# A change to a kernel

A Trainium2 kernel in raw Bass. Each change is traced through the code before it is run; then its result is given, and at the end why.

## The inputs

From the reference program:

~~~python
D_MODEL = 1024
BATCH = 1
SEQ = 256
DEPTH = 2
HEAD_DIM = 128
ROT_DIM = HEAD_DIM // 4
ROPE_THETA = 500000.0
DIL_PAIRS = ((128, 1), (512, 4), (2048, 16))
N_GROUPS = len(DIL_PAIRS)
A_HEADS = D_MODEL // HEAD_DIM
A_WIDTH = A_HEADS * HEAD_DIM
A_QKV = N_GROUPS * A_WIDTH
B_HEADS = D_MODEL // HEAD_DIM
B_KEY = 128
B_VAL = 128
B_WIDTH = B_HEADS * B_VAL
CHUNK = 64
MEM_LEN = 256
MEM_HEADS = 4
MEM_WIDTH = MEM_HEADS * HEAD_DIM
MIX_WIDTH = A_WIDTH + MEM_WIDTH
IN_A = 3 * A_QKV + MEM_WIDTH + MIX_WIDTH
IN_B = 3 * B_HEADS * B_KEY + MEM_WIDTH + MIX_WIDTH
N_A_LAYERS = (DEPTH + 1) // 2
N_B_LAYERS = DEPTH // 2
EPS = 1e-6
ATTN_SCALE = 1.0 / math.sqrt(HEAD_DIM)
DEPTH_2 = 4
N_MIXERS = 3
N_GLA = (DEPTH_2 + 2) // 3
N_MLA = (DEPTH_2 + 1) // 3
N_CONV = DEPTH_2 // 3
ALPHA = (2 * DEPTH_2) ** 0.25
BETA = (8 * DEPTH_2) ** -0.25
LN_EPS = 1e-5
RMS_EPS = 1e-6
PLE_DIM = 256
D_FF = 4 * D_MODEL
MAX_OFFSET = 4096
GLA_HEADS = 4
GLA_DK = D_MODEL // 2 // GLA_HEADS
def setup_inputs(seed=0):
    out = dict(first_inputs(seed))
    for name, value in second_inputs(seed + 1).items():
        if name != "x":
            out[name + "_2"] = value
    return out
def setup_inputs(seed=0):
    import zlib
    import numpy as np
    out = dict(_drawn_inputs(seed))
    spreads = {}
    factors = {'q_gain_a': 8.0,
     'k_gain_a': 8.0,
     'o_gain_b': 2.83,
     'mem_norm_gain': 8.0,
     'mem_q_gain': 8.0,
     'mem_k_gain': 8.0,
     'gla_w_gate_up_2': 2.683,
     'gla_b_gate_2': 7.918,
     'gla_norm_g_2': 8.0,
     'mla_q_norm_2': 8.0,
     'mla_kv_norm_2': 8.0}
    for name, (base, spread) in spreads.items():
        noise = np.random.default_rng([zlib.crc32(name.encode()), seed]).standard_normal(out[name].shape)
        drawn = base * np.exp(spread * noise) if base else spread * noise
        out[name] = __import__('jax').numpy.asarray(drawn.astype(out[name].dtype))
    for name, factor in factors.items():
        out[name] = (out[name] * factor).astype(out[name].dtype)
    return out
~~~

## The kernel

This version passes the check below. Parts that the changes do not touch are left out, as marked.

~~~python
from contextlib import ExitStack
import numpy as np
import concourse.bass as bass
from concourse import mybir
F32 = mybir.dt.float32
F32R = mybir.dt.float32r
BF16 = mybir.dt.bfloat16
U8 = mybir.dt.uint8
I32 = mybir.dt.int32
ALU = mybir.AluOpType
ACT = mybir.ActivationFunctionType
AX_X = mybir.AxisListType.X
P = 128
S = 256
D = 1024
DH = 128
H2 = S // P
UNIT = 2048
RING = 4
AHEAD = 3
LO_AHEAD = 2
EPS = 1e-6
LN_EPS = 1e-5
ALPHA = 8.0 ** 0.25
SCALE = DH ** -0.5
MLA_SCALE = 192.0 ** -0.5
# ... lines 27 to 32 left out
def plan():
    steps, units = [], []
    n = {"p": 0, "pd": 0, "q": 0, "t": 0, "ts": 0, "L": 0, "quad": 0, "src": 0, "second": 0, "vtok": 0, "qk": 0, "gla": 0}
    heads = []
    pipe = []
    def add(step, **f):
        steps.append((step, f))
# ... lines 40 to 58 left out
    def turn_first():
# ... lines 60 to 64 left out
    def drain():
        while waiting or pipe:
            slot(waiting.pop(0) if waiting else None)
    hold = [False]
    behind, posts, due = [], [], []
    def unit(step, what, ahead=True, **f):
        units.append(what)
        m = len(units) - 1
        add(step, n=m, ahead=ahead and not hold[0], **f)
        if hold[0]:
            behind.append(lambda: add("ahead", n=m, on="sv"))
    def release():
        while due:
            due.pop(0)()
        while behind:
            behind.pop(0)()
        due.extend(posts)
        posts.clear()
    late = []
# ... lines 84 to 86 left out
    def pieces(w, col, tag, src="X", feature_major=False, **f):
        g = n["p"]
        n["p"] += 1
        def one(u, ahead=True, between=()):
            f = dict(g=g, u=u, src=src, fm=feature_major)
            unit("proj", (w, "P", u, col), ahead=ahead, banks=(0,) if between else (0, 1), **f)
            if between:
                while between:
                    between.pop(0)()
                add("proj", n=len(units) - 1, ahead=False, banks=(1,), **f)
        def scalar_post():
            scaled = "mem" if src == "M" or w[0] == "w_mem_kv" else "x" if w[0] == "w_in_a" else None
            fields = dict(g=g, tag=tag, src_n=n["src"], heads=len(heads), quad=n["quad"], qk=n["qk"], scaled=scaled, **f)
            n["qk"] += tag == "qk"
            n["pd"] = g + 1
            add("post", on="sv" if tag != "qk" else "s", **fields)
            return fields
        def vector_post(fields):
# ... lines 105 to 113 stand in the diff
        else:
# ... lines 115 to 127 stand in the diff
    def cover_of(w, col, tag, **f):
        g, one, scalar_post, _ = pieces(w, col, tag, **f)
        def last():
            one(1)
            if hold[0]:
                posts.append(scalar_post)
            else:
                scalar_post()
        return g, [lambda: one(0), last]
    def turn(src, h, c, dst, k, pre="tsrc", late=False, a=0, later=0):
        add("turn", src=src, h=h, c=c, dst=dst, k=k, t=n["t"], ts=n["ts"], pre=pre, src_n=n["src"] + later, a=a,
            second=n["second"], q=n["q"], late=late)
        n["t"] += 1
        n["ts"] += 1
        n["src"] += pre == "tsrc"
    def turn_x(src="x", dst="X", pre="tsrc"):
        for h, c in ((0, 0), (0, 1), (1, 0), (1, 1)):
            turn(src, h, c, dst, 4 * c, pre=pre, late=h == c == 1)
    def begin_output(w, rows, src="Y"):
# ... lines 147 to 161 stand in the diff
            before_tail()
        tail(2)
        return g
    def layer_norm(g, early):
# ... lines 166 to 182 left out
    def quad(kind, vg, j0=0, **f):
# ... lines 184 to 225 left out
    g, one, tail = begin_output(("w_out_a", 0), 1536)
# ... lines 227 to 229 left out
    one(0, first=True)
# ... lines 231 to 242 left out
    def turn_tok():
        turn_x("tok", "X")
    project(("w_mem_kv", 1), 0, "qk", gain=1, rot=False, dst="k", before_vector=turn_tok)
    project(("w_in_b", 0), 3072, "qk", gain=0, rot=False, dst="q")
    quad("mem", vg, par=2, g=3)
# ... lines 248 to 254 stand in the diff
            while at and at[0] <= l:
                at.pop(0)
                cover.pop(0)()
            hold[0] = False
            add("lev", kind=kind, hg=hg, l=l, L=L + l, heads=len(heads), gq=gq, pp=pp)
# ... lines 260 to 264 left out
        add("levend", kind=kind, hg=hg, L=L + 8, pp=pp)
        add("oscan", kind=kind, hg=hg, L=L + 9, vg=n["vtok"], j=n["gla"], pp=pp)
        n["gla"] += kind == "gla"
    wb = ("w_in_b", 0)
    project(wb, 2048, "vtok", c=0)
# ... lines 270 to 324 stand in the diff
    def mla():
        project(("mla_w_in", 0), 0, "lat")
        g = n["p"]
# ... lines 328 to 361 left out
        late.extend(lambda h=h: turn("y", h, 1, "Y", 4, pre="o_evac", a=len(heads), late=True) for h in range(H2))
# ... lines 363 to 405 left out
        layer_norm(q, early=True)
# ... lines 407 to 426 left out
        src_n = n["src"]
# ... lines 428 to 470 left out
    for i, (name, kind, u, col) in enumerate(units):
# ... lines 472 to 528 left out
        self.sem, self.count = sem, 0
        self.at = None
    def own(self):
        self.count += 1
        self.at = (self.sem, self.count)
    def other(self, sem, value):
        self.at = (sem, value)
def build(nc, a, steps, units, heads, totals):
    NU = len(units)
    with ExitStack() as ctx:
        def sb(name, shape, dt=F32):
            return ctx.enter_context(nc.sbuf_tensor(name, shape, dt))
        def sem(name):
            return ctx.enter_context(nc.semaphore(name))
        raw = sb("raw", [P, RING, UNIT])
# ... lines 544 to 553 left out
        st = sb("st", [P, 96])
# ... lines 555 to 557 left out
        PP = [ctx.enter_context(nc.psum_tensor(f"project{b}", [P, 512], F32)) for b in range(2)]
        PQ = [ctx.enter_context(nc.psum_tensor(f"output{b}", [P, 512], F32)) for b in range(4)]
        PT = [ctx.enter_context(nc.psum_tensor(f"turn{b}", [P, 512], F32)) for b in range(2)]
        def ar(kib, floats):
            o = int(kib * K)
            return arena[:, o:o + floats]
        def grp(ap, **k):
            return ap.rearrange("p (a b) -> p a b", **k)
        yA = grp(ar(0, 3072), a=2)
# ... lines 567 to 578 left out
        kFB, GB, DB, qFB, ATB = ar(16, 1024), ar(20, 1024), ar(24, 1024), ar(42, 1024), ar(36, 1536)
        ZB = [ar(28, 1024), ar(32, 1024)]
        levelm = ar(46, 512).bitcast(U8).rearrange("p (l s) -> p l s", l=16)
        gainsB = grp(ar(48, 384), a=3)
        glaG = grp(ar(49.5, 512), a=2)
        zmaskB = ar(51.5, 128).bitcast(BF16)
        lng, lnb = ar(0, 1024), ar(4, 1024)
        QE, KE = [ar(0, 1024), ar(8, 1024)], [ar(4, 1024), ar(12, 1024)]
        yG = grp(ar(0, 2048), a=2)
        gsG = [grp(ar(16, 1024), a=2), grp(ar(20, 1024), a=2)]
        qFG, kFG, GG, DG, ATG = ar(24, 1024), ar(28, 1024), ar(32, 1024), ar(36, 1024), ar(40, 1536)
# ... lines 590 to 603 left out
        pp, ple_t, ptok = grp(ar(16, 2048), a=2), grp(ar(24, 1024), a=2), grp(ar(28, 512), a=2)
        small = ar(9, 18)
        posM, tabM = ar(8, 256), [ar(x, 256) for x in range(3)]
        raw_in = [sem(f"raw_in{s}") for s in range(RING)]
        hi_done, lo_pool, lo_dve = sem("hi_done"), sem("lo_pool"), sem("lo_vector")
        unit_begun = sem("unit_begun")
        p_done = [sem(f"p_done{b}") for b in range(2)]
        p_evac = [sem(f"p_evac{b}") for b in range(2)]
        q_done, q_evac = sem("q_done"), sem("q_evac")
        t_done, t_hi = sem("t_done"), sem("t_hi")
        t_evac = [sem(f"t_evac{b}") for b in range(2)]
        tsrc = sem("tsrc")
        sq_ready, qk_ready = sem("sq_ready"), sem("qk_ready")
        s_done, m_ready, p_ready = sem("s_done"), sem("m_ready"), sem("p_ready")
# ... lines 618 to 623 stand in the diff
        relu_ready, hsq_ready, hhi_ready, hlo_ready = (sem(x) for x in ("relu_ready", "hsq_ready", "hhi_ready", "hlo_ready"))
        glr_done, glr_ready = sem("glr_done"), sem("glr_ready")
        glr_hi, glr_lo = sem("glr_hi"), sem("glr_lo")
        consts_in, p_in, ln_in, gla_in = (sem(x) for x in ("consts_in", "p_in", "ln_in", "gla_in"))
        ident_in, sums_ready, scales_ready = (sem(x) for x in ("ident_in", "sums_ready", "scales_ready"))
        x_in, gain_x_in, gain_m_in, a_in, b_in, mla_in, pos_in = (sem(x) for x in ("x_in", "gain_x_in", "gain_m_in", "a_in", "b_in", "mla_in", "pos_in"))
        mem_in = [sem(f"mem_in{h}") for h in range(H2)]
        conv_hi, conv_lo = sem("conv_hi"), sem("conv_lo")
        act_own, dve_own = sem("scalar_own"), sem("vector_own")
        out_done = sem("out_done")
# ... lines 634 to 638 left out
        def gate_buffer(f, b):
            gh = f.get("gh", 0)
# ... lines 641 to 650 left out
            return ((0, 0), (0, 1), (1, 1), (1, 0)) if hd["kind"] == "mem" else ((0, 0), (0, 1), (1, 1))
        def one_sided(g, l):
# ... lines 653 to 658 stand in the diff
            return i - 4 if heads[i]["kind"] == "dil" else 24 + i % 4
        def head_buffers(hd):
# ... lines 661 to 664 left out
        def _(sp):
            def load(dst, src, s):
                sp.dma_start(dst, src).then_inc(s, 16)
# ... lines 668 to 711 left out
        def _(pe):
# ... lines 713 to 760 left out
            def output_pair(n, slot, work, XH, XL, k0, first=False):
                if work[0] == (0, 0):
                    wait_lo(pe, n + 1)
                    begin[0] = True
                for x, u in work:
                    h, c = x // 2, x % 2
                    if (x, u) == (3, 1):
                        begin[0] = True
                    wh = whi[:, (slot + u) % RING, :].rearrange("p (k c) -> p k c", k=2)
                    wl = wlo[:, (slot + u) % RING, :].rearrange("p (k c) -> p k c", k=2)
                    for k in range(2):
                        kk = k0 + 2 * u + k
                        mm = passes(PQ[x][:, :], XH[:, kk, h * P:(h + 1) * P], XL[:, kk, h * P:(h + 1) * P],
                                    wh[:, k, c * 512:(c + 1) * 512], wl[:, k, c * 512:(c + 1) * 512],
                                    first and u == 0 and k == 0, not first and u == 1 and k == 1)
                    if u == 1 and not first:
                        mm.then_inc(q_done, 1)
# ... lines 778 to 860 left out
            for kind, f in steps:
                if kind == "turn":
# ... lines 863 to 873 left out
                    for x in range(4):
                        col = (4 * c + x) * P
# ... lines 876 to 895 left out
                elif kind == "proj":
                    wait_turned("Y" if f["src"] == "M" else "X", whole=f["u"] == 1)
                    xs = (YTh, YTl) if f["src"] == "M" else (XTh, XTl)
                    project_unit(f["n"], f["n"] % RING, f["g"], f["u"], f["fm"], *xs, banks=f["banks"])
                elif kind == "out":
                    wait_turned("Y" if f["src"] == "Y" else "X", whole=False)
# ... lines 902 to 914 stand in the diff
                    output_pair(f["n"], f["n"] % RING, f["work"], XTh, XTl, 0, first=True)
                elif kind == "slot":
                    for stage, i in f["stages"][-1:] + f["stages"][:-1] if f["stages"][-1][0] == "T" else f["stages"]:
# ... lines 918 to 924 stand in the diff
                            pe.wait_ge(p_evac[b], f["gq"])
                    if f["pp"] and l < 2:
                        pe.wait_ge(lev_evac, L)
                    elif L >= 2:
                        pe.wait_ge(lev_evac, L - 1)
                    banks = PP if f["pp"] else PQ[2 * (L % 2):2 * (L % 2) + 2]
# ... lines 931 to 1040 left out
        def _(act):
            last = Last(act_own)
            cnt = dict.fromkeys(("v2a", "a2v", "src", "sq", "qk", "d", "e", "z", "ev", "ln", "gate", "os"), 0)
            def nth(name):
                cnt[name] += 1
                return cnt[name]
# ... lines 1047 to 1051 left out
            def ahead(n):
                if n + AHEAD < NU:
                    hi(n + AHEAD, (n + AHEAD) % RING, (n + AHEAD) // RING + 1)
# ... lines 1055 to 1064 left out
            def post(f):
# ... lines 1066 to 1069 left out
                for b in range(2):
# ... lines 1071 to 1077 left out
                    elif tag == "qk":
                        B = f["quad"] == 7
# ... lines 1080 to 1089 left out
                    elif tag == "gate":
                        gs = gate_buffer(f, b)
# ... lines 1092 to 1107 left out
                    elif tag == "mla" and f["what"] in ("qn", "kn"):
                        dst = qn if f["what"] == "qn" else kn
# ... lines 1110 to 1113 left out
                    elif tag == "cb":
                        act.wait_ge(v2a, nth("v2a"))
                        k0 = 4 * f["j"] + 2 * b
                        act.activation(YTh[:, k0:k0 + 2, :], cy[:, 2 * b:2 * b + 2, :], ACT.Copy).then_inc(conv_hi, 1)
                        last.other(conv_hi, 2 * f["j"] + b + 1)
# ... lines 1119 to 1130 stand in the diff
                    act.activation(ar(12 + 4 * h, 1024), src[:, h, :], ACT.Square, accum_out=sums[:, h:h + 1]).then_inc(sums_ready, 1)
            for kind, f in steps:
                if kind == "memgain" and f["layer"] == 0:
                    for h in range(H2):
# ... lines 1135 to 1143 left out
                elif kind == "init":
# ... lines 1145 to 1147 left out
                    act.wait_ge(v2a, nth("v2a"))
                    act.activation(lbs[:, 0:16], lbs[:, 0:16], ACT.Exp).then_inc(a2v, 1)
                    last.other(a2v, nth("a2v"))
                elif kind == "mlatab":
                    act.wait_ge(v2a, nth("v2a"))
                    act.activation(csM.rearrange("p a s -> p (a s)"), csM.rearrange("p a s -> p (a s)"), ACT.Sin).then_inc(a2v, 1)
                    last.other(a2v, nth("a2v"))
                elif kind == "turn":
                    t, dst = f["t"], {"X": XTh, "Y": YTh, "E": YTh}[f["dst"]]
                    act.wait_ge(t_done, t + 1)
                    nk = 2 if f["src"] == "p" else 4
                    act.activation(dst[:, f["k"]:f["k"] + nk, f["h"] * P:(f["h"] + 1) * P],
# ... lines 1160 to 1172 stand in the diff
                    if f["b"] == 0 and f["ahead"]:
                        ahead(f["n"])
                elif kind == "post":
                    if "s" in f["on"]:
                        post(f)
                elif kind == "slot":
                    for stage, i in f["stages"]:
# ... lines 1180 to 1187 left out
                        elif stage == "S":
                            scale = MLA_SCALE if hd["kind"] == "mla" else SCALE
# ... lines 1190 to 1203 left out
                elif kind == "fgate":
# ... lines 1205 to 1213 left out
                    for j in range(4):
                        x = DB[:, j * S:(j + 1) * S]
                        c = 16 + 4 * f["hg"] + j
                        ins = act.activation(x, x, ACT.Ln, bias=1.0, scale=lbs[:, c - 16 + 8:c - 15 + 8])
                        if j < 3:
                            ins.then_inc(act_own, 1)
                            last.own()
                        else:
                            ins.then_inc(a2v, 1)
                            last.other(a2v, nth("a2v"))
                elif kind == "lev":
                    l, g = f["l"], f["kind"] == "gla"
# ... lines 1226 to 1234 stand in the diff
                    act.activation(glrh[:, 0:P], w, ACT.Copy).then_inc(glr_hi, 1)
# ... lines 1236 to 1245 stand in the diff
                            act.activation(sq[:, b, :], bank[:, :], ACT.Square).then_inc(a2v, 1)
                            last.other(a2v, nth("a2v"))
                    cnt["os"] += 2
# ... lines 1249 to 1324 left out
        def _(dve):
            last = Last(dve_own)
            cnt = dict.fromkeys(("v2a", "a2v", "src", "sq", "qk", "d", "e", "z", "ev", "ln", "gate", "os"), 0)
            def nth(name):
                cnt[name] += 1
                return cnt[name]
# ... lines 1331 to 1333 left out
            def ahead(n):
                if n + LO_AHEAD < NU and not on_pool[n + LO_AHEAD]:
                    lo(n + LO_AHEAD, (n + LO_AHEAD) % RING)
            def rsqrt(y, x, t):
                dve.tensor_scalar(y.bitcast(I32), x.bitcast(I32), -0.5, RSQRT_MAGIC, ALU.mult, ALU.add).then_inc(dve_own, 1)
                last.own()
                dve.wait_ge(*last.at)
                for _ in range(3):
                    dve.scalar_tensor_tensor(out=t, in0=y, scalar=-0.5, in1=y, op0=ALU.mult, op1=ALU.mult).then_inc(dve_own, 1)
                    last.own()
                    dve.wait_ge(*last.at)
                    dve.tensor_tensor(t, t, x, ALU.mult).then_inc(dve_own, 1)
                    last.own()
                    dve.wait_ge(*last.at)
                    dve.scalar_tensor_tensor(out=y, in0=t, scalar=1.5, in1=y, op0=ALU.add, op1=ALU.mult).then_inc(dve_own, 1)
                    last.own()
                    dve.wait_ge(*last.at)
# ... lines 1351 to 1414 left out
            def post(f):
                tag, g = f["tag"], f["g"]
                if tag == "qk":
                    B = f["quad"] == 7
# ... lines 1419 to 1472 left out
                elif tag == "glagate":
                    for m in range(4):
                        if m % 2 == 0:
                            dve.wait_ge(p_done[m // 2], g + 1)
                        ins = dve.tensor_scalar(GG[:, m * S:(m + 1) * S], PP[m // 2][:, (m % 2) * S:(m % 2 + 1) * S],
                                                glab[:, m:m + 1], -1.0, ALU.add, ALU.mult)
                        if m % 2:
                            ins.then_inc(p_evac[m // 2], 1)
                            last.other(p_evac[m // 2], g + 1)
                        else:
                            ins.then_inc(dve_own, 1)
                            last.own()
# ... lines 1485 to 1490 stand in the diff
                    dve.wait_ge(*last.at)
                    scan(GG, DG)
                elif tag == "lat":
                    cnt["sq"] += 2
                    dve.wait_ge(sq_ready, cnt["sq"])
# ... lines 1496 to 1500 left out
                    for h in range(H2):
                        for j in range(2):
                            v = lat[:, h, j * S:(j + 1) * S]
                            ins = dve.scalar_tensor_tensor(out=v, in0=v, scalar=st[:, 24 + 2 * h + j:25 + 2 * h + j],
# ... lines 1505 to 1582 left out
            def stage_of(stage, i):
# ... lines 1584 to 1609 left out
                elif stage == "PV":
                    dve.wait_ge(pv_done, i + 1)
                    src = PQ[3][:, 0:S].rearrange("p (h d) -> p h d", h=2)
                    if kind == "dil":
                        if hd["g"] == 0:
                            dst = yA[:, :, j * P:(j + 1) * P]
                        else:
                            dst = tok[:, hd["g"] - 1, :].rearrange("p (h x) -> p h x", h=2)[:, :, (j % 4) * P:(j % 4 + 1) * P]
# ... lines 1618 to 1620 left out
                    dve.reciprocal(st[:, 88:90], den[:, kept(i), :]).then_inc(dve_own, 1)
# ... lines 1622 to 1624 left out
                    for h in range(H2):
                        ins = dve.tensor_scalar(y[:, h, :], src[:, h, :], st[:, 88 + h:89 + h], None, ALU.mult)
                        if h:
                            ins.then_inc(o_evac, 1)
                            last.other(o_evac, i + 1)
                        else:
                            ins.then_inc(dve_own, 1)
                            last.own()
            def level(f):
# ... lines 1634 to 1644 stand in the diff
                    distances(g, l + 1)
                dve.wait_ge(e_ready, nth("e"))
# ... lines 1647 to 1655 stand in the diff
                    last.own()
                    dve.tensor_tensor(Z[:, :, 0, :], view(k)[:, :, 0, :], view(Dx)[:, :, 0, :], ALU.mult).then_inc(z_ready, 1)
                last.other(z_ready, nth("z"))
                evacuate(f, l - 1, L - 1)
            def halves(l):
                return lambda x: x.rearrange("p (n a b) -> p n a b", a=2, b=1 << (l - 1))
            def distances(g, l):
                view, hb = halves(l), 1 << (l - 1)
# ... lines 1664 to 1678 stand in the diff
                if L:
                    dve.wait_ge(lev_evac, L)
                if one_sided(g, l):
                    hb = 1 << (l - 1)
                    split = dict(n=64 // hb, b=hb)
                    dst = AT[:, :, 0:2, :].rearrange("p j x (n a b) -> p j x n a b", a=2, b=hb)[:, :, :, :, 1, :]
                    src = level_bank(f, l, L)[:, :].rearrange("p (j x n b) -> p j x n b", j=4, x=2, **split)
# ... lines 1686 to 1693 stand in the diff
                        dst = AT[:, 2 * b:2 * b + 2, 0:2, :]
                        if l == 0:
                            m = ident[:, :].unsqueeze(1).unsqueeze(1).to_broadcast([P, 2, 2, P])
                            ins = dve.tensor_tensor(dst, src, m, ALU.mult)
                        else:
                            m = levelm[:, 8 * g + l, :].unsqueeze(1).unsqueeze(1).to_broadcast([P, 2, 2, P])
                            ins = dve.copy_predicated(dst, m, src)
                        if b == 0:
# ... lines 1702 to 1708 stand in the diff
            for kind, f in steps:
                if kind == "init":
                    dve.wait_ge(consts_in, 16)
                    dve.tensor_copy(st[:, 2:4], st[:, 0:2].bitcast(I32)).then_inc(dve_own, 1)
# ... lines 1713 to 1715 left out
                    for h in range(H2):
                        dve.tensor_scalar(ang[:, h, :], small[:, 0:16], st[:, 2 + h:3 + h], None, ALU.mult).then_inc(dve_own, 1)
# ... lines 1718 to 1751 left out
                elif kind == "scales":
# ... lines 1753 to 1755 left out
                    dve.tensor_scalar(sums, sums, 1.0 / D, EPS, ALU.mult, ALU.add).then_inc(dve_own, 1)
# ... lines 1757 to 1765 left out
                        lo(n, n)
                elif kind == "xnorm":
# ... lines 1768 to 1780 stand in the diff
                    if f["b"] == 0 and f["ahead"]:
                        ahead(f["n"])
                elif kind == "turn":
# ... lines 1784 to 1797 left out
                elif kind == "combine":
# ... lines 1799 to 1802 left out
                    M = st[:, 16:24]
# ... lines 1804 to 1850 left out
                elif kind == "ymul":
                    c = f["chunk"]
                    dve.wait_ge(*last.at)
                    for h in range(H2):
                        if f["second"]:
                            y, gs = yG[:, h, c * 512:(c + 1) * 512], gsG[c][:, h, :]
                        else:
                            y = yA[:, h, c * 512:(c + 1) * 512]
                            gs = sqA[:, h, :] if f["layer"] == 0 else gsB[:, h, :] if c == 2 else DB[:, h * 512:(h + 1) * 512]
# ... lines 1860 to 1872 left out
                elif kind == "fgate":
                    hg = f["hg"]
# ... lines 1875 to 1886 left out
                        last.other(glr_lo, 2 * f["j"] + x + 1)
                elif kind == "glagate":
# ... lines 1889 to 1929 stand in the diff
                    dve.tensor_copy(angf, posM.bitcast(I32)).then_inc(dve_own, 1)
                    last.own()
                    dve.wait_ge(*last.at)
# ... lines 1933 to 1938 left out
                    last.own()
                    dve.wait_ge(*last.at)
# ... lines 1941 to 1947 stand in the diff
                            last.other(q_evac, 4 * g + x + 1)
                        dve.wait_ge(*last.at)
                    else:
                        k, x = f["k"], f["x"]
                        dve.wait_ge(q_evac, 4 * g + k + 1)
                        if k == 0:
                            for b in range(2):
                                dve.wait_ge(p_evac[b], f["pg"] + 1)
                        h, cs = x // 2, slice((x % 2) * 512, (x % 2 + 1) * 512)
                        dve.scalar_tensor_tensor(out=ple_t[:, k % 2, :], in0=ple_t[:, k % 2, :], scalar=1.0,
                                                 in1=pp[:, h, cs], op0=ALU.add, op1=ALU.mult).then_inc(dve_own, 1)
# ... lines 1959 to 2057 left out
    steps, units, heads, totals = plan()
# ... lines 2059 to 2069 left out
~~~

## The check

Each version is built for the chip and then run in the instruction-level simulator with its race detector on. The run must end, and the outputs must be finite and agree with the reference within bounds. A version can fail by a data race, a semaphore race, a deadlock, NaN or inf, wrong values, a read of memory that it has not written, or a refusal by the build. The simulator fills memory that was never written with NaN and refuses most reads of bytes that still belong to an earlier tile.

## Change 1, to the kernel above

~~~diff
--- before.py
+++ after.py
@@ -105,9 +105,9 @@
             if tag == "qk":
                 add("post", on="v", **fields)
         return g, one, scalar_post, vector_post
-    def project(w, col, tag, before_vector=None, between=None, **f):
+    def project(w, col, tag, before_vector=None, between=None, ahead=True, behind_post="sv", **f):
         g, one, scalar_post, vector_post = pieces(w, col, tag, **f)
-        one(0, between=late)
+        one(0, ahead=ahead, between=late)
         early = len(waiting) == 4
         if early:
             slot()
@@ -115,13 +115,13 @@
             after_unit()
         if between is not None:
             between()
-        one(1, ahead=tag not in ("qk", "fq"), between=[turn_first] if early else ())
+        one(1, ahead=tag not in ("qk", "fq", "f"), between=[turn_first] if early else ())
         fields = scalar_post()
         m = len(units) - 1
         if before_vector is not None:
             before_vector()
-        if tag in ("qk", "fq"):
-            add("ahead", n=m, on="sv")
+        if tag in ("qk", "fq", "f"):
+            add("ahead", n=m, on=behind_post)
         after_unit()
         vector_post(fields)
         return g
@@ -147,15 +147,15 @@
         g = n["q"]
         n["q"] += 1
         conv = w[0] == "conv_w_out"
-        def one(u, first=False):
-            unit("out", (w, "Q", u, 0), g=g, u=u, first=first, src=src, conv=conv, heads=len(heads))
+        def one(u, first=False, scan=0):
+            unit("out", (w, "Q", u, 0), g=g, u=u, first=first, scan=scan, src=src, conv=conv, heads=len(heads))
         def tail(u):
             unit("tail", (w, "Q", u, 0), g=g, u=u, src=src, ple=False, conv=conv, xs=range(4))
             units.append((w, "Q", u + 1, 0))
         return g, one, tail
     def output(w, src="Y", before_tail=None):
         g, one, tail = begin_output(w, 1024, src)
-        one(0, first=True)
+        one(0, first=True, scan=w[1] + 1 if w[0] == "gla_w_out" else 0)
         flush()
         one(1)
         if before_tail is not None:
@@ -248,7 +248,7 @@
     def levels(kind, hg, cover, pp=False):
         L = n["L"]
         every = 9 / (len(cover) + 1)
-        at = [int((i + 1) * every) for i in range(len(cover))]
+        at = [int((i + 1) * every) - pp for i in range(len(cover))]
         gq = n["pd"]
         for l in range(9):
             hold[0] = True
@@ -270,55 +270,68 @@
     project(wb, 3584 + 1024, "gate", buf="B")
     gf = project(wb, 1024, "f", feature_major=True, hg=0)
     project(wb, 0, "fq", feature_major=True, scale=1.0, hg=0, second=0,
-            between=lambda: add("fgate", hg=0, part=0, gf=gf, heads=len(heads)))
+            between=lambda: (drain(), add("ymul", chunk=2, layer=1, second=0),
+                             add("fgate", hg=0, part=0, gf=gf, heads=len(heads))))
     add("fgate", hg=0, part=1)
-    drain()
-    add("ymul", chunk=2, layer=1, second=0)
+    add("z0", gq=n["pd"])
     n["vtok"], c1 = cover_of(wb, 2048 + 512, "vtok", c=1)
-    c1[0]()
     for h in range(H2):
         turn("y", h, 2, "Y", 8)
+    c1[0]()
     levels("hgrn", 0, c1[1:] + cover_of(wb, 3584, "gate", buf="y", gh=0)[1])
-    add("ymul", chunk=0, layer=1, second=0)
     gf = project(wb, 1024 + 512, "f", feature_major=True, hg=1)
     def turn_y0():
         for h in range(H2):
             turn("y", h, 0, "Y", 0)
-    project(wb, 512, "fq", feature_major=True, scale=1.0, hg=1, second=0,
-            between=lambda: (turn_y0(), add("fgate", hg=1, part=0, gf=gf, heads=len(heads))))
+    project(wb, 512, "fq", feature_major=True, scale=1.0, hg=1, second=0, behind_post="s",
+            between=lambda: (turn_y0(), add("ahead", n=len(units), on="v"),
+                             add("fgate", hg=1, part=0, gf=gf, heads=len(heads))))
     add("fgate", hg=1, part=1)
-    c1 = cover_of(wb, 3584 + 512, "gate", buf="y", gh=1)[1]
-    c1[0]()
-    c1[1]()
+    add("z0", gq=n["pd"])
+    _, one, scalar_post, _ = pieces(wb, 3584 + 512, "gate", buf="y", gh=1)
+    one(0)
+    one(1, ahead="s")
+    behind.append(lambda m=len(units) - 1: add("ahead", n=m, on="v"))
+    scalar_post()
     g, one, tail = begin_output(("w_out_b", 0), 1536)
     levels("hgrn", 1, [lambda: one(0, first=True), lambda: one(1), lambda: one(4)], pp=True)
-    add("ymul", chunk=1, layer=1, second=0)
     one(5)
     for h in range(H2):
         turn("y", h, 1, "Y", 4)
     add("load", what="gla0")
-    tail(2)
-    add("qpost", g=g, post="resid", src_n=n["src"])
-    turn_x(pre="q_evac")
+    last = dict(n=len(units), g=g, u=2, src="Y", ple=False, conv=False)
+    units.extend((("w_out_b", 0), "Q", u, 0) for u in (2, 3))
+    add("tail", work=tuple((x, u) for x in range(3) for u in range(2)), ahead=True, **last)
+    add("qpost", g=g, post="resid", xs=(0, 1, 2), src_n=n["src"])
+    turn("x", 0, 0, "X", 0, pre="q_evac")
+    turn("x", 0, 1, "X", 4, pre="q_evac", late=True)
+    add("tail", work=((3, 0),), ahead=False, **last)
+    turn("x", 1, 0, "X", 0, pre="q_evac")
+    add("tail", work=((3, 1),), ahead=False, **last)
+    add("qpost", g=g, post="resid", xs=(3,), src_n=n["src"])
     n["second"] = 1
     def gla(j):
         w = ("gla_w_in", j)
-        project(w, 0, "fq", feature_major=True, scale=SCALE, second=1)
+        def fill():
+            if j == 0:
+                (turn("x", 1, 1, "X", 4, pre="q_evac", late=True))
+        project(w, 0, "fq", feature_major=True, scale=SCALE, second=1, between=fill)
         add("glrsplit", j=j)
         project(w, 512, "fk", feature_major=True)
         g = n["p"]
         n["p"] += 1
         add("glagate", g=g, j=j)
-        add("post", g=g, tag="glagate", j=j, src_n=0, on="sv", scaled=None)
+        add("post", g=g, tag="glagate", j=j, m=len(units), src_n=0, on="sv", scaled=None)
         n["pd"] = g + 1
-        project(w, 1024, "vtok", c=0)
+        project(w, 1024, "vtok", c=0, ahead=False)
         n["vtok"], cv = cover_of(w, 1024 + 512, "vtok", c=1)
         cg = cover_of(w, 2048, "gate", buf="G", gh=0)[1]
         levels("gla", 0, cv + cg)
-        add("ymul", chunk=0, layer=0, second=1)
-        project(w, 2560, "gate", buf="G", gh=1)
-        for h in range(H2):
-            turn("y", h, 0, "Y", 0)
+        _, one, scalar_post, _ = pieces(w, 2560, "gate", buf="G", gh=1)
+        one(0)
+        one(1, ahead="s", between=[lambda h=h: turn("y", h, 0, "Y", 0) for h in range(H2)])
+        add("ahead", n=len(units) - 1, on="v")
+        scalar_post()
         add("ymul", chunk=1, layer=0, second=1)
         late.extend(lambda h=h: turn("y", h, 1, "Y", 4, late=True) for h in range(H2))
         return ("gla_w_out", j)
@@ -618,6 +631,7 @@
         pt_done, pt_evac = sem("pt_done"), sem("pt_evac")
         pv_done, o_evac = sem("pv_done"), sem("o_evac")
         th_ready = sem("th_ready")
+        scan_read = sem("scan_read")
         d_ready, e_ready, z_ready = sem("d_ready"), sem("e_ready"), sem("z_ready")
         lev_done, lev_evac, os_done = sem("lev_done"), sem("lev_evac"), sem("os_done")
         v2a, a2v = sem("vector_to_scalar"), sem("scalar_to_vector")
@@ -653,6 +667,8 @@
             return 0 < l < 8 and (not g or l == 7)
         def right_halves(x, l):
             return x.rearrange("p (n a b) -> p n a b", a=2, b=1 << (l - 1))[:, :, 1, :]
+        def scalar_evacuates(g, l):
+            return l in ((0, 6, 7, 8) if g else (6, 7, 8))
         def level_bank(f, l, L):
             return PP[l % 2] if f["pp"] else PQ[2 * (L % 2)]
         def kept(i):
@@ -902,13 +918,16 @@
                     xs = (YTh, YTl) if f["src"] == "Y" else (XTh, XTl)
                     if f["conv"]:
                         pe.wait_ge(conv_lo, f["u"] + 1)
+                    if f["scan"]:
+                        pe.wait_ge(scan_read, f["scan"])
                     output_unit(f["n"], f["n"] % RING, 4 * f["g"], f["first"], *xs, 2 * f["u"], heads_done=f["heads"])
                 elif kind == "tail":
                     wait_turned(f["src"])
                     if f["conv"]:
                         pe.wait_ge(conv_lo, 4)
                     xs = (YTh, YTl) if f["src"] == "Y" else (XTh, XTl)
-                    output_pair(f["n"], f["n"] % RING, tuple((x, u) for x in f["xs"] for u in range(2)), *xs, 2 * f["u"])
+                    output_pair(f["n"], f["n"] % RING, f.get("work") or tuple((x, u) for x in f["xs"] for u in range(2)),
+                                *xs, 2 * f["u"])
                 elif kind == "half":
                     wait_turned("X", whole=f["whole"])
                     pe.wait_ge(q_evac, 4 * f["g"] - 2 + 2 * f["h"])
@@ -918,7 +937,8 @@
                         slot_stage(stage, i)
                 elif kind == "lev":
                     l, L, g = f["l"], f["L"], f["kind"] == "gla"
-                    pe.wait_ge(z_ready, L + 1)
+                    if l or not g:
+                        pe.wait_ge(z_ready, L + 1)
                     if l == 0:
                         pe.wait_ge(o_evac, f["heads"])
                         for b in range(2):
@@ -1119,12 +1139,43 @@
                     elif tag == "ple":
                         copy_bank(b, g, pp[:, b, f["b"] * 512:(f["b"] + 1) * 512])
                 if tag == "glagate":
+                    ahead(f["m"])
                     act.wait_ge(v2a, nth("v2a"))
                     act.activation(DG, DG, ACT.Exp, scale=-1.0).then_inc(act_own, 1)
                     last.own()
                     act.wait_ge(*last.at)
                     act.activation(DG, DG, ACT.Ln, bias=1.0).then_inc(a2v, 1)
                     last.other(a2v, nth("a2v"))
+            def evacuate(f, l, L):
+                g = f["kind"] == "gla"
+                if not scalar_evacuates(g, l):
+                    return
+                AT = (ATG if g else ATB).rearrange("p (j x t) -> p j x t", j=4, x=3)
+                banks = PP if f["pp"] else PQ[2 * (L % 2):2 * (L % 2) + 2]
+                act.wait_ge(lev_done, L + 1)
+                if L:
+                    act.wait_ge(lev_evac, L)
+                both = [bank[:, :].rearrange("p (j x t) -> p j x t", j=2, x=2) for bank in banks]
+                compact = level_bank(f, l, L)[:, :].rearrange("p (j x t) -> p j x t", j=4, x=2)
+                if l == 8:
+                    moves = [(AT[:, :, 2, :], banks[0][:, :].rearrange("p (j t) -> p j t", j=4))]
+                elif l == 7:
+                    moves = [(AT[0:64, :, 0:2, 64:128], compact[0:64])]
+                elif l == 6 and not g:
+                    moves = [(AT[64 * n:64 * n + 32, :, 0:2, 64 * n + 32:64 * n + 64],
+                              compact[64 * n:64 * n + 32, :, :, 32 * n:32 * n + 32]) for n in range(2)]
+                elif l == 6:
+                    moves = [(AT[32 * n:32 * n + 32, 2 * b:2 * b + 2, 0:2, 32 * (n ^ 1):32 * (n ^ 1) + 32],
+                              both[b][32 * n:32 * n + 32, :, :, 32 * (n ^ 1):32 * (n ^ 1) + 32])
+                             for b in range(2) for n in range(4)]
+                else:
+                    moves = [(AT[64 * n:64 * n + 64, 2 * b:2 * b + 2, 0:2, 64 * n:64 * n + 64],
+                              both[b][64 * n:64 * n + 64, :, :, 64 * n:64 * n + 64]) for b in range(2) for n in range(2)]
+                for dst, src in moves[:-1]:
+                    act.activation(dst, src, ACT.Copy).then_inc(act_own, 1)
+                    last.own()
+                act.activation(*moves[-1], ACT.Copy).then_inc(lev_evac, 1)
+                last.other(lev_evac, L + 1)
             load(gain_m, a["mem_norm_gain"][0:1, :].to_broadcast([P, D]), gain_m_in)
             def squares(src, sums):
                 for h in range(H2):
@@ -1160,13 +1211,13 @@
                                               PT[t % 2][:, 0:nk * P].rearrange("p (k t) -> p k t", k=nk), ACT.Copy).then_inc(t_hi, 1)
                     last.other(t_hi, f["ts"] + 1)
                 elif kind in ("proj", "out", "rope"):
-                    if f["ahead"]:
+                    if f["ahead"] in (True, "s"):
                         ahead(f["n"])
                 elif kind == "ahead":
                     if "s" in f["on"]:
                         ahead(f["n"])
                 elif kind == "tail":
-                    if not f["ple"]:
+                    if not f["ple"] and f["ahead"]:
                         ahead(f["n"])
                         ahead(f["n"] + 1)
                 elif kind in ("latfm", "lattm"):
@@ -1226,9 +1277,19 @@
                     if l:
                         act.wait_ge(d_ready, 8 * (f["L"] // 9) + l)
                         Dx, s = decay_buffer(g, l), -1.0 / 16 if g else 1.0
-                        ins = act.activation(Dx, Dx, ACT.Exp, scale=s)
+                        if l < 8:
+                            ins = act.activation(Dx, Dx, ACT.Exp, scale=s)
+                        else:
+                            Dv = Dx.rearrange("p (n a b) -> p n a b", a=2, b=P)
+                            Gv = (GG if g else GB).rearrange("p (n a b) -> p n a b", a=2, b=P)
+                            act.activation(Dv[:, :, 1, :], Gv[:, :, 1, :], ACT.Exp, scale=s).then_inc(act_own, 1)
+                            last.own()
+                            ins = act.activation(Dv[:, :, 0, :], Dv[:, :, 0, :], ACT.Exp, scale=s)
                         ins.then_inc(e_ready, 1)
                         last.other(e_ready, nth("e"))
+                        evacuate(f, l - 1, f["L"] - 1)
+                elif kind == "levend":
+                    evacuate(f, 8, f["L"])
                 elif kind == "glrsplit":
                     act.wait_ge(gla_in, 48 * (f["j"] + 1))
                     w = glrw.rearrange("p k c -> p (k c)")
@@ -1236,10 +1297,8 @@
                     act.activation(glrh[:, P:2 * P], w, ACT.Copy).then_inc(glr_hi, 1)
                 elif kind == "oscan":
                     g = f["kind"] == "gla"
-                    sq = grp(DG if g else DB, a=2)
                     for r in range(2 if g else 1):
-                        if r:
-                            act.wait_ge(v2a, nth("v2a"))
+                        sq = grp((DG if r else GG) if g else DB, a=2)
                         for b in range(2):
                             bank = (PQ[2 * r + b] if g else PP[b] if f["pp"] else PQ[b])
                             act.wait_ge(os_done, cnt["os"] + (r if g else b) + 1)
@@ -1485,6 +1544,7 @@
                     dve.wait_ge(*last.at)
                     dve.scalar_tensor_tensor(out=DG, in0=GG, scalar=-1.0, in1=GG, op0=ALU.mult, op1=ALU.max).then_inc(v2a, 1)
                     last.other(v2a, nth("v2a"))
+                    ahead(f["m"])
                     dve.wait_ge(a2v, nth("a2v"))
                     dve.scalar_tensor_tensor(out=DG, in0=GG, scalar=0.0, in1=DG, op0=ALU.max, op1=ALU.add).then_inc(dve_own, 1)
                     last.own()
@@ -1634,11 +1694,10 @@
                 l, L, g = f["l"], f["L"], f["kind"] == "gla"
                 q, k = (qFG, kFG) if g else (qFB, kFB)
                 if l == 0:
-                    for b in range(2):
-                        dve.wait_ge(p_evac[b], f["gq"])
-                    dve.wait_ge(*last.at)
-                    dve.tensor_copy(st[:, 92:93], st[:, 93:94]).then_inc(z_ready, 1)
-                    last.other(z_ready, nth("z"))
+                    if g:
+                        zero = ATG.rearrange("p (j x t) -> p j x t", j=4, x=3)[64:128, :, 0:2, 0:64]
+                        dve.memset(zero, 0.0).then_inc(z_ready, 1)
+                        last.other(z_ready, nth("z"))
                     distances(g, 1)
                     return
                 if l < 8:
@@ -1647,9 +1706,9 @@
                 Dx = decay_buffer(g, l)
                 view = halves(l)
                 if g and l < 7:
-                    dve.tensor_tensor(QE[l % 2], q, Dx, ALU.mult).then_inc(dve_own, 1)
-                    last.own()
-                    dve.tensor_tensor(KE[l % 2], k, Dx, ALU.mult).then_inc(z_ready, 1)
+                    both = ar((0, 8)[l % 2], 2048).rearrange("p (a b) -> p a b", a=2)
+                    dve.tensor_tensor(both, ar(24, 2048).rearrange("p (a b) -> p a b", a=2),
+                                      Dx.unsqueeze(1).to_broadcast([P, 2, 1024]), ALU.mult).then_inc(z_ready, 1)
                 else:
                     Z = view(QE[l % 2] if g else ZB[l % 2])
                     dve.tensor_tensor(Z[:, :, 1, :], view(q)[:, :, 1, :], view(Dx)[:, :, 1, :], ALU.mult).then_inc(dve_own, 1)
@@ -1664,15 +1723,15 @@
                 Gv, Dv = view(GG if g else GB), view(decay_buffer(g, l))
                 mid = Gv[:, :, 0, hb - 1:hb].to_broadcast([P, 1024 // (2 * hb), hb])
                 dve.wait_ge(*last.at)
-                if l == 8:
-                    dve.tensor_copy(Dv[:, :, 1, :], Gv[:, :, 1, :]).then_inc(dve_own, 1)
-                else:
+                if l < 8:
                     dve.tensor_tensor(Dv[:, :, 1, :], Gv[:, :, 1, :], mid, ALU.subtract).then_inc(dve_own, 1)
-                last.own()
+                    last.own()
                 dve.tensor_tensor(Dv[:, :, 0, :], mid, Gv[:, :, 0, :], ALU.subtract).then_inc(d_ready, 1)
                 last.other(d_ready, nth("d"))
             def evacuate(f, l, L):
                 g = f["kind"] == "gla"
+                if scalar_evacuates(g, l):
+                    return
                 AT = (ATG if g else ATB).rearrange("p (j x t) -> p j x t", j=4, x=3)
                 banks = PP if f["pp"] else PQ[2 * (L % 2):2 * (L % 2) + 2]
                 dve.wait_ge(lev_done, L + 1)
@@ -1686,8 +1745,6 @@
                     m = levelm[:, 8 * g + l, :].rearrange("p (x n b) -> p x n b", x=2, **split)
                     m = m.unsqueeze(1).to_broadcast([P, 4, 2, 64 // hb, hb])
                     ins = dve.copy_predicated(dst, m, src)
-                elif l == 8:
-                    ins = dve.tensor_copy(AT[:, :, 2, :], banks[0][:, :].rearrange("p (j t) -> p j t", j=4))
                 else:
                     for b in range(2):
                         src = banks[b][:, :].rearrange("p (j x t) -> p j x t", j=2, x=2)
@@ -1702,7 +1759,7 @@
                             ins.then_inc(dve_own, 1)
                             last.own()
                 ins.then_inc(lev_evac, 1)
-                last.other(lev_evac, nth("ev"))
+                last.other(lev_evac, L + 1)
             dve.memset(st[:, 92:96], 1.0).then_inc(dve_own, 1)
             last.own()
             dve.wait_ge(*last.at)
@@ -1768,13 +1825,13 @@
                     dve.wait_ge(b_in, 16 * 7)
                     norm(xres, gain_x, ar(28, 1024), gain_x_in, 32)
                 elif kind in ("proj", "out", "rope"):
-                    if f["ahead"]:
+                    if f["ahead"] in (True, "v"):
                         ahead(f["n"])
                 elif kind == "ahead":
                     if "v" in f["on"]:
                         ahead(f["n"])
                 elif kind == "tail":
-                    if not f["ple"]:
+                    if not f["ple"] and f["ahead"]:
                         ahead(f["n"])
                         ahead(f["n"] + 1)
                 elif kind in ("latfm", "lattm"):
@@ -1889,41 +1946,63 @@
                     dve.wait_ge(glr_done, f["j"] + 1)
                     dve.tensor_copy(glrT, PP[0][0:16, 0:S]).then_inc(glr_ready, 1)
                     last.other(glr_ready, f["j"] + 1)
+                elif kind == "z0":
+                    for b in range(2):
+                        dve.wait_ge(p_evac[b], f["gq"])
+                    dve.wait_ge(*last.at)
+                    dve.tensor_copy(st[:, 92:93], st[:, 93:94]).then_inc(z_ready, 1)
+                    last.other(z_ready, nth("z"))
                 elif kind == "lev":
                     level(f)
                 elif kind == "levend":
                     evacuate(f, 8, f["L"])
                 elif kind == "oscan":
                     g = f["kind"] == "gla"
-                    sq = DG if g else DB
-                    ng, w = (4, 256) if g else (8, 128)
-                    for r in range(2 if g else 1):
+                    rows, ng, w = (2, 4, 256) if g else (1, 8, 128)
+                    gain = glaG[:, f["j"], :] if g else gainsB[:, 2, :]
+                    n = ng // 2
+                    dve.wait_ge(*last.at)
+                    for h in range(H2):
+                        gs = gsG[0][:, h, :] if g else yA[:, h, f["hg"] * 512:f["hg"] * 512 + 512]
+                        gs = gs.rearrange("p (x d) -> p x d", x=n)
+                        dve.scalar_tensor_tensor(out=gs, in0=gs, scalar=0.5, in1=gain.unsqueeze(1).to_broadcast([P, n, w]),
+                                                 op0=ALU.mult, op1=ALU.mult).then_inc(dve_own, 1)
+                        last.own()
+                    for r in range(rows):
                         dve.wait_ge(a2v, nth("a2v"))
                         dve.wait_ge(a2v, nth("a2v"))
-                        sv = st[:, 16:16 + ng]
-                        ins = dve.tensor_reduce(sv, sq.rearrange("p (a b) -> p a b", a=ng), AX_X, ALU.add)
-                        if g and r == 0:
-                            ins.then_inc(v2a, 1)
-                            last.other(v2a, nth("v2a"))
-                        else:
-                            ins.then_inc(dve_own, 1)
-                            last.own()
-                        dve.wait_ge(*last.at)
-                        dve.tensor_scalar(sv, sv, 1.0 / w, EPS, ALU.mult, ALU.add).then_inc(dve_own, 1)
+                        sq = (DG if r else GG) if g else DB
+                        dve.tensor_reduce(st[:, 16 + ng * r:16 + ng * r + ng], sq.rearrange("p (a b) -> p a b", a=ng), AX_X,
+                                          ALU.add).then_inc(dve_own, 1)
                         last.own()
-                        dve.wait_ge(*last.at)
-                        rsqrt(st[:, 24:24 + ng], sv, st[:, 80:80 + ng])
-                        gain = glaG[:, f["j"], :] if g else gainsB[:, 2, :]
-                        for b in range(2):
-                            n = ng // 2
-                            src = PQ[2 * r + b] if g else PP[b] if f["pp"] else PQ[b]
+                    dve.wait_ge(*last.at)
+                    dve.tensor_scalar(st[:, 16:24], st[:, 16:24], 1.0 / w, EPS, ALU.mult, ALU.add).then_inc(dve_own, 1)
+                    last.own()
+                    dve.wait_ge(*last.at)
+                    rsqrt(st[:, 24:32], st[:, 16:24], st[:, 80:88])
+                    for c in range(rows):
+                        for h in range(H2):
                             for x in range(n):
-                                dst = (yG[:, r, b * 512 + x * w:b * 512 + (x + 1) * w] if g
-                                       else DB[:, b * 512 + x * w:b * 512 + (x + 1) * w])
-                                c = 24 + b * n + x
-                                dve.scalar_tensor_tensor(out=dst, in0=src[:, x * w:(x + 1) * w], scalar=st[:, c:c + 1],
-                                                         in1=gain, op0=ALU.mult, op1=ALU.mult).then_inc(dve_own, 1)
-                                last.own()
+                                at = slice(c * 512 + x * w, c * 512 + (x + 1) * w)
+                                if g:
+                                    src, y = PQ[2 * h + c], yG[:, h, at]
+                                    by = gain if c else gsG[0][:, h, at]
+                                    r = 24 + 4 * h + 2 * c + x
+                                else:
+                                    src = (PP if f["pp"] else PQ)[h]
+                                    y = by = yA[:, h, f["hg"] * 512 + x * w:f["hg"] * 512 + (x + 1) * w]
+                                    r = 24 + 4 * h + x
+                                ins = dve.scalar_tensor_tensor(out=y, in0=src[:, x * w:(x + 1) * w], scalar=st[:, r:r + 1],
+                                                               in1=by, op0=ALU.mult, op1=ALU.mult)
+                                if c == 0 and x == n - 1:
+                                    ins.then_inc(tsrc, 1)
+                                    last.other(tsrc, nth("src"))
+                                elif c == 1 and h == 1 and x == n - 1:
+                                    ins.then_inc(scan_read, 1)
+                                    last.other(scan_read, f["j"] + 1)
+                                else:
+                                    ins.then_inc(dve_own, 1)
+                                    last.own()
                 elif kind == "mlatab":
                     dve.wait_ge(pos_in, 16)
                     angf, k_, r_ = tabM
@@ -1941,7 +2020,7 @@
                 elif kind == "qpost":
                     g = f["g"]
                     if f["post"] == "resid":
-                        for x in range(4):
+                        for x in f.get("xs", range(4)):
                             dve.wait_ge(q_done, 4 * g + x + 1)
                             r = xres[:, x // 2, (x % 2) * 512:(x % 2 + 1) * 512]
                             dve.tensor_tensor(r, r, PQ[x][:, :], ALU.add).then_inc(q_evac, 1)
~~~

### Trace

1. Hunks in order.
- `project` gains `ahead` and `behind_post`; tag "f" joins the late-ahead set. `begin_output`/`output` gain `scan`. Covers under `pp` move one level earlier.
- The plan adds `z0`, drops three `ymul` steps, uses `one(1, ahead="s")` twice with an extra `add("ahead", ..., on="v")`, splits the w_out_b tail and `turn_x`, and gives glagate `m`.
- New semaphore `scan_read` and helper `scalar_evacuates`. PE waits on `scan_read`, takes `work`, and skips `z_ready` at gla level 0.
- ACT: `ahead` in glagate, level evacuation into ATG/ATB, level-8 exp from GG/GB, squares into GG and DG.
- DVE: memset of ATG, merged QE/KE product, `oscan` that folds in the gate, `xs` in qpost.

2. `scan`: `pe.wait_ge(scan_read, f["scan"])` wants 1 for j=0 and 2 for j=1. DVE increments once per gla oscan, at c=1, h=1, x=1. That is its last read of PQ[0..3], so the next output's overwrite is ordered.

3. Do the tsrc counts survive the dropped ymuls? Chunk 0 of gla and both hgrn chunks now increment at `c == 0 and x == n - 1`, once per h, which is two per oscan. Two turns follow each. The gate is first read at the in-place 0.5·gain product, behind `dve.wait_ge(*last.at)`. The gate post's DVE lines are left out.

4. `lev_evac` now has two incrementing engines. ACT waits `lev_done >= L+1` and `lev_evac >= L`; DVE's path keeps the same pair. For gla, ACT adds 1 at l=0, DVE at l=1..5, ACT at 6..8. Each increment follows an observed predecessor, so no wait has two possible meeters. No cycle appears: ACT at lev 7 issues exp 7 before waiting for level 6, and DVE evacuates level 5 in its lev 6.

5. Coverage of ATG. At l=0 ACT copies the 64×64 diagonal blocks unmasked. Levels 1 to 6 are two-sided for gla and overwrite every off-diagonal pair inside a block (hb 1 to 32). Level 7 fills [0:64, t 64:128]. The remaining [64:128, t 0:64] is the memset. That memset shares no byte with the ACT copies, and PE meets it through `z_ready >= L+2` at l=1. For hgrn l=6, n=1 the source is compact[64:96, 32:64] and the destination t 96:128, which matches the `(n a b)` view with b=32.

6. Dropped DVE `p_evac` wait at gla level 0: are qFG and kFG ordered before level 1 reads them? Glagate waits `p_done >= g+1`. Reusing those PP banks needs the fk evacuation, though PE's own wait is in left-out lines. ACT's exp, later on its strict FIFO, also precedes `e_ready`. The merged product is contiguous: QE[0] at 0 KiB with KE[0] at 4, QE[1] at 8 with KE[1] at 12, qFG at 24 with kFG at 28.

7. Level 8: `d_ready` follows the last DVE read and write of that buffer's left half. ACT then writes right and left halves, and `e_ready` sits on the second. GG is overwritten by ACT squares only after `os_done`, which follows the level work. The v2a increment and its wait vanish together.

8. Glagate `ahead(f["m"])`: m is the index of vtok's unit 0. That unit is built with ahead=False, so each engine runs it once. The fq hg=1 case is similar: `behind_post="s"` leaves DVE to the `between` step with n=len(units), which is the index of the coming unit 1 (built ahead=False). Once each.

9. Now `one(1, ahead="s")`. `one` calls `unit(..., ahead=ahead, ...)`, and `unit` holds `add(step, n=m, ahead=ahead and not hold[0], **f)`, a line the diff leaves alone. In Python, `"s" and not hold[0]` with hold[0] False is `"s" and True`, which is True. The string is lost and the step carries ahead=True.

10. Consequence on ACT: `f["ahead"] in (True, "s")` holds, so it runs once, as wanted. On DVE: `f["ahead"] in (True, "v")` also holds, so DVE runs `ahead(n)` at the proj step. Then the explicit `add("ahead", n=len(units) - 1, on="v")` runs `ahead(n)` again with the same n. In hgrn 1 the second comes from `behind`; in gla, for j=0 and j=1, it follows the turns.

11. Is the second call harmless? DVE's `ahead` is `if n + LO_AHEAD < NU and not on_pool[n + LO_AHEAD]: lo(...)`. No printed guard remembers a done unit. In all three places n+2 is unit 1 of an output projection (w_out_b or gla_w_out). Only `on_pool[n+2]` being true would silence it; that table is left out. The explicit "v" step is meaningful only where DVE does own that unit.

12. If DVE owns it, the low part of unit n+2 is built twice into wlo[(n+2)%4]. PE's own wait for the low part needs no second completion before reading that slot as weights. The raw slot (n+2)%4 can likewise be released after the first pass, letting the load of n+6 meet the second read. If `lo` increments `lo_vector` each time, later counts run one ahead, so PE could read a slot before it is written. `lo`'s body is left out, but `lo_dve` is the semaphore named for this purpose.

13. Split tail: work (0..2, both u), then (3,0), then (3,1), so x=3 gets its q_done at the third piece. DVE's qpost for x 0..2 precedes turns (0,0), (0,1), (1,0); PE can finish those before (3,1). No cycle. `begin[0]` falls on (3,1), the last piece. Ahead runs only at the first.

14. Weighing: the main arithmetic and semaphore rewrites close. The ATG diagonal copies are the riskiest new writes and are closed by levels 1 to 7 plus the memset. The standing fault is the "s" flag collapsing to True, which duplicates DVE's low-part work on a ring slot. It bites unless all three units belong to the pool engine. Forecast: a data race on the wlo or raw ring slot, with a real chance of passing through `on_pool`.

Verdict before the run: it fails with a data race (chance of passing: 42 in 100).

### Result

The version failed with a data race.

~~~text
RaceCondition: Single-core race (core 0)
READ(raw) without proper synchronization with prior op WRITE(raw) that updates raw_in3 to 336, but this READ only waited on raw_in3 >= 320. The prior op is SDMA packets on HWDGE queue of SP (qSPDynamicHW) engines 0,1,2,3,4,5,6,7,8,9,10,11,12,13,14,15 (#102 on engine 0).
Prior Instruction I-234 :  SP DMACopy wait:S[lo_vector]>=80 out=[dt.float32@raw_set+6144:[[8192, 128], [1, 2048]]] in=[dt.float32@in_units_set+21757952:[[2048, 128], [1, 2048]]] queue=qSPDynamicHW mode=Copy oob_is_err=True cce_op=AluOpType.bypass single_packet=False ant_dge_precooked=True  update:S[raw_in3]+=16
Current Instruction I-14350 : DVE TensorTensor wait:S[hi_done]>=80 out=[dt.float32r@wlo_set+6144:[[8192, 128], [1, 2048]]] in=[dt.float32@raw_set+6144:[[8192, 128], [1, 2048]], dt.float32r@whi_set+6144:[[8192, 128], [1, 2048]]] op=AluOpType.subtract  update:S[lo_vector]++1
~~~

## Trying a fix

Steps 9 to 12 found it: the second `ahead` on DVE rereads `raw` slot 3 (`raw_in3` 320, likely unit 79), while `lo_vector` 80 already admitted the load to 336. Operand order in `unit` must keep "s"; that one line serves every `ahead="s"` call.

~~~diff
--- before.py
+++ after.py
@@ -71,5 +71,5 @@
         units.append(what)
         m = len(units) - 1
-        add(step, n=m, ahead=ahead and not hold[0], **f)
+        add(step, n=m, ahead=not hold[0] and ahead, **f)
         if hold[0]:
             behind.append(lambda: add("ahead", n=m, on="sv"))
~~~

With `hold[0]` False the expression now yields "s", so ACT acts at the step and DVE only at its explicit `add("ahead", ..., on="v")`. A True or False flag, and any held unit, gives the same value as before. The DVE pass now comes later, which could expose an ordering fault or a cycle in left-out lines, and the race may have hidden a second fault in the new evacuations. The printed counts close, so a pass is likely. Chance of passing: 84 in 100.

The patched version deadlocked.

~~~text
DeadlockException: Deadlock detected!
simulate(): machine quiescent with 35 timeline(s) still parked — deadlock:
  core 0 I-11292: parked on SemWait { wait: SyncWait { sync_type: semaphore, id: 107, ant_name: Some("unit_begun"), wait_mode: sem_ge_imm, wait_value: Some(84), wait_reg: None }, receive_overhead_ns: 8 }
  core 0 I-11294: parked on DeviceAcquire { device: Engine { engine: Activation, component: WAIT_STAGE }, role: OTHER, parts: DeviceParts { mask: 65535, mode: 0 } }
  core 0 I-11296: parked on DeviceAcquire { device: Engine { engine: Activation, component: WAIT_STAGE }, role: OTHER, parts: DeviceParts { mask: 65535, mode: 0 } }
  core 0 I-11298: parked on DeviceAcquire { device: Engine { engine: Activation, component: WAIT_STAGE }, role: OTHER, parts: DeviceParts { mask: 65535, mode: 0 } }
[cut]
~~~

### A second try, on top of the first

The race is gone, and a deadlock that it hid now shows; the message is cut. The Activation queue is held by a wait for `unit_begun` 84, likely `ahead(83)` of the split w_out_b tail, units 82 and 83. In `output_pair` the second begin comes at `(3, 1)`, now the third piece. ACT still runs both aheads at the first piece, before its turn copies. PE's third turn reuses the first turn's PT bank, likely after `t_evac`, which needs that copy: a cycle, which step 13 denied. The repair must keep `ahead(n)` at the first piece and put `ahead(n + 1)` after the last. Moving both could park DVE, whose `lo(85)` needs `hi(85)`. Other printed tails stay whole.

~~~diff
--- before.py
+++ after.py
@@ -302,5 +302,6 @@
     last = dict(n=len(units), g=g, u=2, src="Y", ple=False, conv=False)
     units.extend((("w_out_b", 0), "Q", u, 0) for u in (2, 3))
-    add("tail", work=tuple((x, u) for x in range(3) for u in range(2)), ahead=True, **last)
+    add("tail", work=tuple((x, u) for x in range(3) for u in range(2)), ahead=False, **last)
+    add("ahead", n=last["n"], on="sv")
     add("qpost", g=g, post="resid", xs=(0, 1, 2), src_n=n["src"])
     turn("x", 0, 0, "X", 0, pre="q_evac")
@@ -309,4 +310,5 @@
     turn("x", 1, 0, "X", 0, pre="q_evac")
     add("tail", work=((3, 1),), ahead=False, **last)
+    add("ahead", n=last["n"] + 1, on="sv")
     add("qpost", g=g, post="resid", xs=(3,), src_n=n["src"])
     n["second"] = 1
~~~

ACT can copy all three turns before it waits for the begin at `(3, 1)`, so PE reaches that piece. Each engine still runs each ahead once and in unit order, so the counts do not move. DVE's `lo(85)` comes after ACT's `hi(85)`. The remaining risk is in left-out lines, `wait_turned` between the pieces above all, and in the gla level code, which the run may not have reached. A pass is more likely than not. Chance of passing: 75 in 100.

The patched version passed the check.

The pass confirms the two patches together, in the simulator only, as the patched version was not run on a chip. They cure both faults and keep the split tail, giving up the early place of `ahead(n + 1)`. Whether DVE's share had to move was not tested alone. "Moving both could park DVE" holds only if DVE's own aheads stay at the first piece. "The repair must" is therefore too strong: the wait for the begin at `(3, 1)` has only to follow the turn copies that PE needs before that piece, and no printed line forces `ahead(n)` to stay at the first piece. The wait on `t_evac` and the meaning of `unit_begun` 84 were guessed, since their lines are left out. That the parked wait is ACT's is inferred from the Activation instructions parked after it.

## Why change 1 failed

One pass per unit may release a ring slot, because each DVE pass increments `lo_vector` and the load goes by that count. Before the change every printed `ahead` flag was boolean, so `and not` lost nothing, and no printed line named a unit twice for one engine.

A chip would be exposed too. The Trainium skill's page "Trainium Architecture — The Big Picture" calls unsynchronised concurrent access to the same memory a real hazard, and here unit 83's weights could be subtracted against unit 79's high part.

The second rule concerns the split tail. An engine that runs its queue in order may not wait for a begin that PE reaches only after later work of that same engine. Before the change the whole tail preceded `turn_x`, so PE reached `(3, 1)` without any of those turn copies.

The trace in hindsight. The forecast of a data race was right. Steps 9 to 11 decided it: "s" collapses to True and DVE runs `ahead` twice with one n. Step 12 named the reported pair: with n = 77, "the load of n+6" is unit 83 meeting the second read of unit 79.

Step 13's "No cycle" does not hold, and the first try's run shows it. The step weighed qpost and the turns against PE, and noted that "Ahead runs only at the first", but did not follow ACT's wait there to the begin at `(3, 1)`. Its "PE can finish those before (3,1)" falls with it, and step 14's "The standing fault" named one fault where two stood. The race had hidden that deadlock.

The first run settles the `on_pool` doubt for unit 79, since DVE issues the subtract, and shows that each pass increments `lo_vector`. Step 12's early PE read rests on left-out lines and was not seen. Step 6's PP reuse also rests on left-out waits, though the patched version passed with it. The patched version no longer has the double pass in any of the three places.

To carry over. When a boolean plan flag gains string values, follow it through every expression between caller and consumer. Here `and not` turned "s" into True, so check that each ring-slot step whose semaphore frees the slot still runs exactly once per unit. When a step is split around other work, check that each wait stays behind the work of its own engine that its signal now needs.
